# A change to a kernel

A Trainium2 kernel in raw Bass. Each change is traced through the code before it is run; then its result is given, and at the end why.

## The inputs

From the reference program:

~~~python
D_MODEL = 1024
BATCH = 1
SEQ = 256
DEPTH = 2
GRID_W = 64
CTX_LEN = 256
HEAD_DIM = 64
BLOCK = 128
WINDOW = 128
ROPE_BASE = 10000.0
NORM_EPS = 1e-6
NEG_INF = -1e30
N_BRANCH = 4
BRANCH_WIDTH = 256
RW_HEADS = 4
RW_WIDTH = RW_HEADS * HEAD_DIM
RW_DECAY_LORA = 64
RW_AAA_LORA = 64
RW_MV_LORA = 32
RW_GATE_LORA = 128
RW_GN_EPS = 64e-5
SW_HEADS = 4
SW_KV_HEADS = 2
MLA_HEADS = 4
MLA_NOPE = 64
MLA_ROPE = 32
MLA_V = 64
MLA_Q_RANK = 256
MLA_KV_RANK = 128
GA_HEADS = 4
GA_KV_HEADS = 2
D_FF = 3584
N_EXPERTS = 8
TOP_K = 2
D_FF_EXPERT = 3584
MOE_BLOCK = 128
IN_WIDTHS = (4 * RW_WIDTH,
             SW_HEADS * HEAD_DIM, SW_KV_HEADS * HEAD_DIM, SW_KV_HEADS * HEAD_DIM,
             MLA_Q_RANK, MLA_KV_RANK, MLA_ROPE,
             GA_HEADS * HEAD_DIM, GA_KV_HEADS * HEAD_DIM, GA_KV_HEADS * HEAD_DIM,
             N_BRANCH * D_MODEL)
kernel_name = 'hybrid_flow_backbone'
~~~

The reference program's inputs, by name, type and shape:

~~~text
x: float32 [1, 256, 1024]
c: float32 [1, 1024]
ctx: float32 [1, 256, 1024]
c_ctx: float32 [1024]
w_mod: float32 [2, 1024, 6144]
b_mod: float32 [2, 6144]
norm1: float32 [2, 1024]
norm2: float32 [2, 1024]
w_in: float32 [2, 1024, 6560]
w_branch: float32 [2, 4, 256, 1024]
w_out: float32 [2, 1024, 1024]
rw_mu: float32 [2, 2, 1024]
rw_w0: float32 [2, 2, 256]
rw_w1: float32 [2, 2, 256, 64]
rw_w2: float32 [2, 2, 64, 256]
rw_a0: float32 [2, 2, 256]
rw_a1: float32 [2, 2, 256, 64]
rw_a2: float32 [2, 2, 64, 256]
rw_v0: float32 [1, 256]
rw_v1: float32 [1, 256, 32]
rw_v2: float32 [1, 32, 256]
rw_g1: float32 [2, 256, 128]
rw_g2: float32 [2, 128, 256]
rw_k_k: float32 [2, 256]
rw_k_a: float32 [2, 256]
rw_r_k: float32 [2, 256]
rw_ln_w: float32 [2, 256]
rw_ln_b: float32 [2, 256]
sw_sink: float32 [2, 4]
mla_q_norm: float32 [2, 256]
mla_w_uq: float32 [2, 256, 384]
mla_kv_norm: float32 [2, 128]
mla_w_ukv: float32 [2, 128, 512]
ga_q_norm: float32 [2, 64]
ga_k_norm: float32 [2, 64]
ffn_w1: float32 [1, 1024, 3584]
ffn_w3: float32 [1, 1024, 3584]
ffn_w2: float32 [1, 3584, 1024]
moe_router: float32 [1, 1024, 8]
moe_w1: float32 [1, 8, 1024, 3584]
moe_w3: float32 [1, 8, 1024, 3584]
moe_w2: float32 [1, 8, 3584, 1024]
final_norm: float32 [1024]
~~~

## The kernel

This version passes the check below. Parts that the changes do not touch are left out, as marked.

~~~python
import numpy as np
import concourse.bass as bass
from concourse import mybir
from contextlib import ExitStack
P = 128
D = 1024
KD = D // P
CTX = 256
LAT = 256
TOK = CTX + LAT
DEPTH = 2
UW = 2048
UC = UW // KD
RING = 4
MOE_RING = 7
HALF = UW // 2
CH = 128
NCH = TOK // CH
HD = 64
EXPERTS = 8
FF = 3584
FT = FF // P
PAIRS = FF // UC
SLOTS = 128
# ... lines 25 to 30 stand in the diff
LARGEST = BIG_PASSES[0]
LAST_TURN = 2
# ... lines 33 to 55 left out
CN = {}
_n = 0
# ... lines 58 to 64 stand in the diff
FIRST_CN = CN["heads"]
PROJ_UNITS, MERGE_UNITS, OUT_UNITS = 10, 20, 4
# ... lines 67 to 110 left out
QC, KC, VC, PTB = 20, 24, 28, 34
# ... lines 112 to 125 left out
        rows, cols = key
# ... lines 127 to 131 left out
    def tick(self, sem, *step):
        by = 1 + self.left_out.pop(sem.name, 0)
        self.count[sem.name] = self.count.get(sem.name, 0) + by
        self.marks[step] = (sem.name, self.count[sem.name])
        return sem, by
# ... lines 137 to 144 left out
def backbone(nc, wstream, small, vecs, consts, router, xin, out, known):
# ... lines 146 to 148 left out
    with ctx:
        def sb(name, shape, dt=F32):
            return ctx.enter_context(nc.sbuf_tensor(name, shape, dt))
        def sem(name):
            return ctx.enter_context(nc.semaphore(name))
# ... lines 154 to 173 left out
        half = sb("half", [P, 2, 2, NCH])
# ... lines 175 to 186 left out
        bank = [ctx.enter_context(nc.psum_tensor(f"bank{i}", [P, TOK], F32)) for i in range(8)]
        unit_loaded = [sem(f"unit_loaded{i}") for i in range(RING)]
        moe_loaded = [sem(f"moe_loaded{i}") for i in range(MOE_RING)]
# ... lines 190 to 194 left out
        products = sem("products")
# ... lines 196 to 198 left out
        tick = book.tick
        by_name = {s.name: s for s in (unit_used, products, vectors, scalars, pooled)}
        def done(*step):
            name, value = book.known.get(step, ("products", 1))
            return by_name[name], value
# ... lines 204 to 207 left out
        def C(name, n=128, at=0):
            return cn[:, CN[name] + at:CN[name] + at + n]
        def S(name, at=0, n=128):
            return sm[:, SM[name] + at:SM[name] + at + n]
        def rows(h):
            return slice(HD * (h % 2), HD * (h % 2) + HD)
# ... lines 214 to 284 left out
        ftm = T(0, 4).rearrange("p a b -> p (a b)").rearrange("p (t d) -> p t d", t=2)
        acc = T(4, 4).rearrange("p a b -> p (a b)").rearrange("p (k t) -> p k t", k=KD)
        def part(name, shape, at):
            return nc.alloc_sbuf_tensor_at(name, shape, F32R, offset=at)
# ... lines 289 to 292 left out
        more = T(25, 12).rearrange("p a b -> p (a b)").rearrange("p (s w) -> p s w", s=MOE_RING - RING)
# ... lines 294 to 299 left out
                   "gates": (split_tiles("h_high_gates", 8), h_low),
# ... lines 301 to 313 left out
        def moe_slot(q):
            s = q % MOE_RING
            r = (DENSE_UNITS + s) % RING
            return (ring[:, r, :], ring_low[:, r, :]) if s < RING else (more[:, s - RING, :], more_low[:, s - RING, :])
# ... lines 318 to 324 left out
        xh = part("tokens_high", [P, KD, SLOTS], tile_at(8))
        xl = part("tokens_low", [P, KD, SLOTS], tile_at(10))
        gh = part("hidden_high", [P, FT, SLOTS], tile_at(14))
        xs = nc.alloc_sbuf_tensor_at("tokens", [P, KD, SMALL], F32, offset=tile_at(8))
        gs = nc.alloc_sbuf_tensor_at("hidden", [P, FT, SMALL], F32, offset=tile_at(14))
        gl = part("hidden_low", [P, FT, SLOTS], hT_at)
        def order_room(name, shape, at, dt=F32):
# ... lines 332 to 335 left out
        count8, place8, room8, more8, until8, since8, left8 = (
# ... lines 337 to 344 left out
        ys = part("y_rows_high", [P, D], tile_at(21))
        yl = part("y_rows_low", [P, D], tile_at(41))
        slot_gate = rs[:, 0:1]
# ... lines 348 to 360 stand in the diff
        by_name.update({s.name: s for s in (more_products, more_scalars, more_vectors)})
        e_products, e_scalars, e_vectors = sem("e_products"), sem("e_scalars"), sem("e_vectors")
        moe_used = sem("moe_used")
        half_out, half_added = sem("half_out"), sem("half_added")
# ... lines 365 to 367 left out
        def in_pass(i, *step):
            name, value = book.known.get(step, ("e_products", 1))
            s = by_name[name]
# ... lines 371 to 376 stand in the diff
            return PAIRS * (i - (sum(b < i for b in BIG_PASSES) if isinstance(i, int) else len(BIG_PASSES)))
# ... lines 378 to 388 left out
        def _(sp):
# ... lines 390 to 457 left out
        def _(pe):
            def mm(o, lhsT, rhs, first=True, last=True):
                return nc.tensor.matmul(o, lhsT, rhs, start=first, stop=last)
# ... lines 461 to 1214 left out
            mm(bank[6][:, 16:24], C("ones"), picked[:, 0, :], True, False)
            mm(bank[6][:, 16:24], C("ones"), picked[:, 1, :], False, True).then_inc(*tick(products, "ranks"))
            turn_tokens(0)
            turn_tokens(1)
            def gather_tokens(b, slots):
                for k in range(4):
                    for t in range(2):
                        ins = mm(bank[b][:, k * slots:(k + 1) * slots], ftm[:, t, (4 * b + k) * P:(4 * b + k + 1) * P],
                                 pm[:, 0, t, 0:slots], t == 0, t == 1)
                return ins
# ... lines 1225 to 1248 stand in the diff
                kind = "wide" if wide else "small"
                slots_next = SLOTS if wide_next else SMALL
                to = slice(0, SLOTS if wide else SMALL)
                full = isinstance(i, int) and i == LARGEST
                def here(*step):
                    return in_pass(i, kind, *step)
                def before(*step):
                    return in_pass(i - 1, *step)
# ... lines 1257 to 1289 stand in the diff
                    ins.then_inc(*tick(e_products, kind, "hidden turned", p))
                def scatter_last(g):
                    if g < 2:
                        pe.wait_ge(*before("y kept", g))
                        pe.wait_ge(*before("gathered low" if wide else "gathered kept", g))
# ... lines 1295 to 1323 stand in the diff
                        if not wide and b == 0 and p >= 2:
# ... lines 1325 to 1332 stand in the diff
                    if p == 3:
                        for g in range(2, 4):
                            scatter_last(g)
                    if p == 5:
                        pe.wait_ge(*here("gates picked"))
# ... lines 1338 to 1341 left out
                            ins = nc.tensor.transpose(bank[0][:, t * P:(t + 1) * P], pm[:, 0, t, :], C("ident"))
                        ins.then_inc(*tick(e_products, kind, "gates turned"))
                        if full:
                            pe.wait_ge(*done("more gates picked"))
                            pe.wait_ge(*here("added", 3))
                            for t in range(2):
                                mm(bank[1][:, LAT:LAT + 2], pm2[:, 1, t, :], C("ones", 2), t == 0, t == 1)
                            for t in range(2):
                                ins = nc.tensor.transpose(bank[1][:, t * P:(t + 1) * P], pm2[:, 0, t, :], C("ident"))
                            ins.then_inc(*tick(more_products, "more gates turned"))
                pe.wait_ge(*here("tokens picked"))
                for b in range(2):
                    pe.wait_ge(*(here("added", 3) if b else here("gates kept")))
                    if full and b:
                        pe.wait_ge(*done("more gates kept"))
                    gather_tokens(b, slots_next).then_inc(*tick(e_products, kind, "gathered", b))
# ... lines 1358 to 1373 stand in the diff
                                                   for n in range(2) for c in range(2)])
                    else:
                        by_unit(2 * PAIRS + q,
# ... lines 1377 to 1391 stand in the diff
                    pe.wait_ge(*done("square", ("final",), k))
# ... lines 1393 to 1395 left out
            pe.sem_inc(e_products, per_pass(e_products))
            pe.sem_inc(moe_used, MOE_UNITS)
            pe.wait_ge(*done("first picked"))
            for b in range(2):
                for t in range(2):
                    pe.wait_ge(*done("tokens kept", 2 * t + b))
                gather_tokens(b, SMALL).then_inc(*tick(products, "first gathered", b))
            for i in range(BIG_PASSES[-1] + 1):
                expert_pass(i, i + 1 in BIG_PASSES)
            with pe.Fori(BIG_PASSES[-1] + 1, EXPERTS) as i:
                expert_pass(i)
# ... lines 1407 to 1423 left out
        def _(act):
            act.dma_start(cn[:, 0:FIRST_CN], consts[:, 0:FIRST_CN]).then_inc(const_loaded, 16)
            def f(o, i, func, **kw):
                return nc.scalar.activation(o, i, func, **kw)
# ... lines 1428 to 1843 left out
            def expert_pass(i, wide_next=False):
# ... lines 1845 to 1849 left out
                def here(*step):
                    return in_pass(i, kind, *step)
                def before(*step):
                    return in_pass(i - 1, *step)
                def keep(o, src, after, *name):
                    act.wait_ge(*here(*after))
                    f(o, src, ACT.Copy).then_inc(*tick(e_scalars, kind, *name))
# ... lines 1857 to 1871 left out
                def keep_hidden(p):
                    keep((gh if wide else gs)[:, 2 * p:2 * p + 2, :],
                         bank[5 - 3 * (p % 2)][:, 0:LAT].rearrange("p (k t) -> p k t", k=2)[:, :, to], ("hidden turned", p),
                         "hidden kept", p)
# ... lines 1876 to 1880 left out
                def second_half(p):
                    act.wait_ge(*here("spent", 2 * p + 1))
                    if p >= 2:
                        act.wait_ge(*here("hidden", p - 2))
                    f(halves_of[p % 2], bank[3 + p % 2][SMALL:SLOTS, :], ACT.Copy).then_inc(half_out, 1)
                def small_gate(p):
# ... lines 1887 to 1927 stand in the diff
                        keep(ptg[:, :], bank[0][:, 0:LAT], ("gates turned",), "gates kept")
                        if full:
                            act.wait_ge(*done("more gates turned"))
                            f(slot_gate2, bank[1][:, LAT:LAT + 1], ACT.Copy)
                            f(ptg2[:, :], bank[1][:, 0:LAT], ACT.Copy).then_inc(*tick(more_scalars, "more gates kept"))
                for b in range(2):
                    slots_next = SLOTS if wide_next else SMALL
                    act.wait_ge(*here("spent", 2 * PAIRS - 1))
                    keep((xh if wide_next else xs)[:, 4 * b:4 * b + 4, :], bank[b][:, 0:4 * slots_next].rearrange("p (k t) -> p k t", k=4), ("gathered", b),
# ... lines 1937 to 1952 stand in the diff
                        act.wait_ge(*here("spent", MOE_UNITS - 1))
                        for n in range(2):
# ... lines 1955 to 1963 stand in the diff
                pass_end(e_scalars, kind)
            for b in range(2):
                act.wait_ge(*done("first gathered", b))
# ... lines 1967 to 1983 left out
        def _(dve):
# ... lines 1985 to 1990 left out
            def chain(ins):
                fresh[0] += 1
                ins.then_inc(*tick(vectors, "chain", fresh[0]))
                own()
# ... lines 1995 to 2303 left out
                step(vx.tensor_tensor(FG_of[n % 2][:, 0], DD[:, 1], mask("eye64"), ALU.add), "F1", l, n)
# ... lines 2305 to 2350 left out
                step(vx.tensor_tensor(FG_of[n % 2][:, 1], DD[:, 0], mask("eye64"), ALU.add), "G1", l, n)
# ... lines 2352 to 2544 left out
            for l in range(DEPTH):
# ... lines 2546 to 2563 left out
                if l == 0:
                    at = LAYER_START[l]
                    weights_low(at + FFN_AT + 4)
                    def hidden_low(k):
                        dve.wait_ge(*done("hidden high", l, k))
                        step(vx.tensor_tensor(hid_low[:, k, :], T(k), hid_high[:, k % 4, :].bitcast(F32), ALU.subtract),
                             "hidden low", l, k)
# ... lines 2571 to 2575 left out
                        step(vx.tensor_tensor(T(t), T(28 + t % 2), bank[4 + t % 4][:], ALU.mult), "hidden", l, t)
# ... lines 2577 to 2587 left out
                            add_square(("n1", 1), t - 1, slice(0, TOK))
# ... lines 2589 to 2602 stand in the diff
            def slot_parts(wide):
                return [(slice(0, SLOTS), C("iota", SLOTS))] if wide else \
# ... lines 2605 to 2633 left out
            def order_experts():
                vx.memset(over_f[:], 0.0)
                chain(vx.scalar_tensor_tensor(left8[:], count8[:], 8.0, C("lane8", 8), ALU.mult, ALU.subtract))
                chain(vx.tensor_scalar(left8[:, 0:1], left8[:, 0:1], 16.0 * TOK, None, ALU.add))
                chain(vx.tensor_tensor(over8[:], by_rows_of(left8[:], 8), by_columns_of(left8[:], 8), ALU.is_gt))
                chain(vx.reduce_sum(place8[:], over8[:], AX.X))
# ... lines 2640 to 2646 stand in the diff
                for n in (2, 3):
                    chain(vx.scalar_tensor_tensor(more8[:], left8[:], n * SMALL + 0.5, more8[:], ALU.is_gt, ALU.add))
# ... lines 2649 to 2656 left out
                chain(vx.tensor_tensor(chosen[:, 0:n, :], by_rows_of(place8[:], n), by_columns_of(C("place", n), n),
                                       ALU.is_equal))
            def choose_again():
                n, m = EXPERTS - 1, AGAIN + 1
                chain(vx.tensor_tensor(chosen[:, n:n + m, :], by_rows_of(until8[:], m), by_columns_of(C("iota", m), m),
                                       ALU.is_gt))
                chain(vx.tensor_tensor(chosen_of[:, n:n + m, :], by_rows_of(since8[:], m), by_columns_of(C("iota", m), m),
                                       ALU.is_le))
# ... lines 2665 to 2674 left out
                chain(vx.scalar_tensor_tensor(shift_of[:], C("iota", m), float(SMALL), shift_of[:], ALU.mult, ALU.add))
# ... lines 2676 to 2702 left out
            def expert_pass(i, wide_next=False):
                wide = not is_small(i)
                first = isinstance(i, int) and i == 0
                full = isinstance(i, int) and i == LARGEST
                kind = "wide" if wide else "small"
                slots_next = SLOTS if wide_next else SMALL
                book.again(e_vectors)
                def here(*step):
                    return in_pass(i, kind, *step)
                def before(*step):
                    return in_pass(i - 1, *step)
                def low(q):
                    if not wide or not AHEAD <= q < MOE_UNITS:
# ... lines 2716 to 2721 stand in the diff
                    add_rows(g).then_inc(*tick(e_vectors, kind, "added", g))
                def hidden_low(p):
                    if not wide:
                        book.leave_out(e_vectors)
                        return
                    dve.wait_ge(*here("hidden kept", p))
                    vx.tensor_tensor(gl[:, 2 * p:2 * p + 2, :], bank[5 - 3 * (p % 2)][:, 0:LAT].rearrange("p (k t) -> p k t", k=2),
                                     gh[:, 2 * p:2 * p + 2, :].bitcast(F32), ALU.subtract)\
                        .then_inc(*tick(e_vectors, kind, "hidden low", p))
                def hidden(p):
# ... lines 2732 to 2736 left out
                def add_half(p):
                    dve.wait_ge(half_out, small_turn(i) + (p + 1))
                    vx.tensor_tensor(halves_of[p % 2], halves_of[p % 2], bank[3 + p % 2][0:SMALL, :], ALU.add)\
                        .then_inc(half_added, 1)
                def small_hidden(p):
                    dve.wait_ge(*here("silu", p))
                    if p >= 2:
# ... lines 2744 to 2793 stand in the diff
                    if p == 2:
                        pick_gates(i).then_inc(*tick(e_vectors, kind, "gates picked"))
                        if full:
                            pick_more_gates().then_inc(*tick(more_vectors, "more gates picked"))
# ... lines 2798 to 2801 left out
                    if p == 9:
                        dve.wait_ge(*here("gates turned"))
                        pick_tokens(i + 1, wide_next).then_inc(*tick(e_vectors, kind, "tokens picked"))
                        if isinstance(i, int) and i + 1 == LARGEST:
                            pick_more().then_inc(*tick(more_vectors, "more tokens picked"))
                for b in range(2):
                    if not wide_next:
                        book.leave_out(e_vectors)
                        continue
                    dve.wait_ge(*here("gathered kept", b))
                    dve.wait_ge(*here("hidden", PAIRS - 1))
# ... lines 2813 to 2836 stand in the diff
                    half_of = slice(n * 512, (n + 1) * 512)
                    vx.scalar_tensor_tensor(yl[:, half_of], bank[6 + n][:], slot_gate,
# ... lines 2839 to 2850 stand in the diff
            for i in range(BIG_PASSES[-1] + 1):
# ... lines 2852 to 2877 left out
    def put(tiles):
        nonlocal n
        k, _, w = tiles.shape
        for b in range(2):
            stream[n].reshape(P, 2, KD, P)[:, b, :k, :max(0, min(P, w - b * P))] = tiles[:, :, b * P:b * P + P].transpose(1, 0, 2)
        n += 1
# ... lines 2884 to 2905 left out
        gates = w_in[l].reshape(KD, P, -1)[:, :, 2464:]
# ... lines 2907 to 2936 left out
        wide = e[i, :2 * PAIRS].reshape(PAIRS, 2, P, KD // 2, 2, UC)
# ... lines 2938 to 2976 left out
    tokens = np.concatenate([ctx[0], x[0]], 0)
# ... lines 2978 to 2981 left out
def constants():
    cn = np.zeros((P, NCN), np.float32)
    def put(name, m):
        cn[:m.shape[0], CN[name]:CN[name] + m.shape[1]] = m
# ... lines 2986 to 2997 left out
    put("eye64", np.tile(np.eye(HD), (2, 1)))
# ... lines 2999 to 3011 left out
    put("cos64", np.tile(np.cos(a), (4, 1)))
    put("sin64", np.tile(np.sin(a), (4, 1)))
    put("rot64", np.kron(np.eye(2), turn(HD)))
    a = angles(32)
    put("cos96", np.concatenate([np.ones((HD, LAT)), np.tile(np.cos(a), (2, 1))]))
    put("sin96", np.concatenate([np.zeros((HD, LAT)), np.tile(np.sin(a), (2, 1))]))
# ... lines 3018 to 3022 left out
    band = np.where(np.abs(q - k) <= 128, 0.0, NEG)
# ... lines 3024 to 3029 stand in the diff
    put("sel", ((row % 32 == place % 2) & (row // 32 % 2 == place // 2)) * 1.0)
# ... lines 3031 to 3037 left out
    for _ in range(2):
# ... lines 3039 to 3046 left out
~~~

## The check

Each version is built for the chip and then run in the instruction-level simulator with its race detector on. The run must end, and the outputs must be finite and agree with the reference within bounds. A version can fail by a data race, a semaphore race, a deadlock, NaN or inf, wrong values, a read of memory that it has not written, or a refusal by the build. The simulator fills memory that was never written with NaN and refuses most reads of bytes that still belong to an earlier tile.

## Change 1, to the kernel above

~~~diff
--- before.py
+++ after.py
@@ -25,6 +25,7 @@
 MOE_UNITS = 3 * PAIRS
 AHEAD = 3
 SMALL = SLOTS // 2
+MORE = SLOTS // 4
 BIG_PASSES = (1, 3)
 BIG_PLACES = (1, 2)
 PLACE_OF_PASS = (1, 3, 2, 4, 5, 6, 7)
@@ -58,7 +59,7 @@
 for _name, _w in (("ones", 128), ("sel", 4), ("ident", 128), ("heads", 128), ("rot64", 128), ("rot96", 128), ("tri", 128),
                   ("cos64", 256), ("sin64", 256), ("cos96", 256), ("sin96", 256), ("band", 512),
                   ("strict0", 128), ("strict1", 128), ("incl0", 128), ("incl1", 128),
-                  ("near0", 64), ("near1", 64), ("far0", 64), ("far1", 64), ("eye64", 64), ("iota", 256), ("lane8", 8), ("sel8", 8), ("place", 7)):
+                  ("near0", 64), ("near1", 64), ("far0", 64), ("far1", 64), ("eye64", 64), ("iota", 256), ("lane8", 8), ("sel8", 8), ("place", 7), ("fold", MORE)):
     CN[_name] = _n
     _n += _w
 NCN = _n
@@ -348,13 +349,13 @@
         pm = T(23).rearrange("p (g t s) -> p g t s", g=2, t=2)
         ptg = part("slot_rows", [P, LAT], tile_at(24))
         past_layers, past_tables = vfirst_at, (cn_at + 4 * CN["sin64"] + 31) // 32 * 32
-        gh2 = part("more_hidden", [P, FT, SLOTS], past_layers)
-        ptg2 = part("more_slot_rows", [P, LAT], past_layers + 4 * FT * SLOTS)
-        ghid2 = nc.alloc_sbuf_tensor_at("more_ghid", [P, UC], F32, offset=past_layers + 4 * (FT * SLOTS + LAT))
-        x2 = part("more_tokens", [P, KD, SLOTS], past_tables)
-        ys2 = part("more_rows_high", [P, D], past_tables)
-        halves2 = nc.alloc_sbuf_tensor_at("more_halves", [P, 2, UW // KD * 2], F32, offset=past_tables + 4 * D)
-        yl2 = part("more_rows_low", [P, D], past_tables + 4 * D)
+        gh2 = nc.alloc_sbuf_tensor_at("more_hidden", [P, FT, MORE], F32, offset=past_layers)
+        gact2 = nc.alloc_sbuf_tensor_at("more_gact", [P, 2, 2, MORE], F32, offset=past_layers + 4 * FT * MORE)
+        ptg2 = part("more_slot_rows", [P, LAT], past_layers + 4 * (FT + 4) * MORE)
+        ys2 = part("more_rows_high", [P, D // 2], past_layers + 4 * ((FT + 4) * MORE + LAT))
+        yl2 = part("more_rows_low", [P, D // 2], past_layers + 4 * ((FT + 4) * MORE + LAT + D // 2))
+        x2 = nc.alloc_sbuf_tensor_at("more_tokens", [P, KD, MORE], F32, offset=past_tables)
+        halves2 = nc.alloc_sbuf_tensor_at("more_halves", [P, 2, 2 * UC], F32, offset=past_tables + 4 * KD * MORE)
         slot_gate2 = rs[:, 1:2]
         pm2 = T(ROWS).rearrange("p (g t s) -> p g t s", g=2, t=2)
         more_products, more_scalars, more_vectors = sem("more_products"), sem("more_scalars"), sem("more_vectors")
@@ -371,6 +372,8 @@
             return s, (i + 1) * per_pass(s) + value
         BOUNDARY = [(name, b) for name in ("y kept", "gathered kept", "gathered low") for b in range(2)] + \
             [(name, q) for name in ("next high", "next low") for q in range(AHEAD - (name == "next low"))]
+        def more_bank(p):
+            return bank[6 + p % 2 if p else 4]
         def is_small(i):
             return not isinstance(i, int) or i not in BIG_PASSES
         def small_turn(i):
@@ -1225,24 +1228,43 @@
             def gather_more():
                 for k in range(KD):
                     for t in range(2):
-                        ins = mm(bank[3][:, k * SMALL:(k + 1) * SMALL], ftm[:, t, k * P:(k + 1) * P], pm2[:, 0, t, 0:SMALL],
+                        ins = mm(bank[3][:, k * MORE:(k + 1) * MORE], ftm[:, t, k * P:(k + 1) * P], pm2[:, 0, t, 0:MORE],
                                  t == 0, t == 1)
                 ins.then_inc(*tick(more_products, "more gathered"))
+            def quarter(g):
+                return slice(g * MORE, (g + 1) * MORE)
+            def more_gate_up(q):
+                p, b = q // 2, q % 2
+                if b == 0 and p >= 3:
+                    pe.wait_ge(*done("more half out", p - 2))
+                for k in range(4):
+                    ins = mm(more_bank(p)[quarter(k), :], x2[:, 4 * b + k, :], moe_slot(q)[0][:, k * TOK:(k + 1) * TOK],
+                             b == 0, b == 1)
+                ins.then_inc(*tick(more_products, "more spent", q))
+            def more_down(q):
+                pe.wait_ge(*done("more hidden", q))
+                for n in range(2):
+                    for c in range(2):
+                        ins = mm(bank[0][quarter(2 * n + c), :], gh2[:, 2 * q + c, :],
+                                 moe_slot(2 * PAIRS + q)[0][:, c * D + n * 512:c * D + n * 512 + 512], q == 0, q == PAIRS - 1)
+                ins.then_inc(*tick(more_products, "more spent", 2 * PAIRS + q))
             def turn_more(p):
-                pe.wait_ge(*done("more hidden", p))
+                pe.wait_ge(*done("more half out", p))
                 if p >= 2:
-                    pe.wait_ge(*done("more hidden low", p - 2))
-                for c in range(2):
-                    ins = nc.tensor.transpose(bank[5 - 3 * (p % 2)][:, LAT + c * P:LAT + (c + 1) * P],
-                                              ghid2[:, c * P:(c + 1) * P], C("ident"))
+                    pe.wait_ge(*in_pass(LARGEST, "wide", "hidden low", p - 2))
+                for j in range(4):
+                    ins = mm(bank[5 - 3 * (p % 2)][:, LAT + j * MORE:LAT + (j + 1) * MORE],
+                             halves2[:, p % 2, j * P:(j + 1) * P], C("fold", MORE))
                 ins.then_inc(*tick(more_products, "more turned", p))
             def scatter_rows(g, more=False):
-                parts = [(ys, ptg), (yl, ptg)] + ([(ys2, ptg2), (yl2, ptg2)] if more else [])
                 for c in range(2):
-                    cols = slice((2 * g + c) * P, (2 * g + c + 1) * P)
-                    for n, (y, rows_at) in enumerate(parts):
-                        ins = mm(bank[g % 2][:, c * LAT:(c + 1) * LAT], y[:, cols], rows_at[:, :], n == 0,
-                                 n == len(parts) - 1)
+                    at = (2 * g + c) * P
+                    half_of, at2 = rows(at // 512), at % 512
+                    parts = [(ys[:, at:at + P], ptg[:, :]), (yl[:, at:at + P], ptg[:, :])]
+                    if more:
+                        parts += [(y[half_of, at2:at2 + P], ptg2[half_of, :]) for y in (ys2, yl2)]
+                    for n, (left, right) in enumerate(parts):
+                        ins = mm(bank[g % 2][:, c * LAT:(c + 1) * LAT], left, right, n == 0, n == len(parts) - 1)
                 return ins
             def expert_pass(i, wide_next=False):
                 wide = not is_small(i)
@@ -1257,33 +1279,42 @@
                 def hidden_ready(p):
                     return here("hidden low" if wide else "hidden kept", p)
                 def small_unit(q, factors):
-                    pe.wait_ge(moe_loaded[q % MOE_RING], i * (16 * MOE_UNITS // MOE_RING) + 16 * (q // MOE_RING + 1))
+                    loaded(q)
                     for o, left, cols, first, last in factors:
                         ins = mm(o, left, moe_slot(q)[0][:, cols], first, last)
                     ins.then_inc(*tick(moe_used, kind, "spent", q))
-                def by_unit(q, factors, low_done, more=(), more_room=()):
+                def by_unit(q, factors, low_done, beside=None):
                     low = moe_slot(q)[1]
                     high = moe_high(q)
                     pe.wait_ge(*(here("high", q) if q >= AHEAD else before("next high", q)))
                     for o, left, cols, first, _ in factors:
                         mm(o, left[0], high[:, cols], first, False)
                         mm(o, left[1], high[:, cols], False, False)
-                    for room_free in more_room:
-                        pe.wait_ge(*room_free)
-                    for o, left, cols, first, _ in more:
-                        mm(o, left, high[:, cols], first, False)
+                    if beside is not None:
+                        beside()
                     pe.wait_ge(*low_done)
                     for o, left, cols, _, last in factors:
                         ins = mm(o, left[0], low[:, cols], False, last)
-                    for o, left, cols, _, last in more:
-                        ins = mm(o, left, low[:, cols], False, last)
                     return ins.then_inc(*tick(moe_used, kind, "spent", q))
+                def loaded(q):
+                    pe.wait_ge(moe_loaded[q % MOE_RING], i * (16 * MOE_UNITS // MOE_RING) + 16 * (q // MOE_RING + 1))
+                def more_ahead(q):
+                    if q < 2 * PAIRS - 2:
+                        loaded(q + 2)
+                        if q + 2 in (2, 4):
+                            pe.wait_ge(*before("y kept", (q + 2) // 2 % 2))
+                        more_gate_up(q + 2)
+                    if 2 * PAIRS <= q < MOE_UNITS - 2:
+                        loaded(q + 2)
+                        more_down(q + 2 - 2 * PAIRS)
                 book.again(moe_used)
                 book.again(e_products)
                 def turn_hidden(p):
                     pe.wait_ge(*here("hidden", p))
                     if p >= 2:
                         pe.wait_ge(*hidden_ready(p - 2))
+                    if full:
+                        pe.wait_ge(*done("more hidden", p))
                     for c in range(2):
                         o, h = bank[5 - 3 * (p % 2)][:, c * P:c * P + to.stop], ghid[to, p % 2, c * P:(c + 1) * P]
                         ins = nc.tensor.transpose(o, h, C("ident")) if wide else mm(o, h, C("ident", SMALL)[to, :])
@@ -1295,29 +1326,28 @@
                     else:
                         pe.wait_ge(*here("added", g - 2))
                     if isinstance(i, int) and i == LARGEST + 1:
-                        pe.wait_ge(*done("more y kept", 1))
+                        pe.wait_ge(*done("more y kept"))
                     scatter_rows(g, isinstance(i, int) and i == LARGEST + 1).then_inc(*tick(e_products, kind, "scattered", g))
                 for p in range(PAIRS):
                     for b in range(2):
                         q = 2 * p + b
                         if q == 0:
                             pe.wait_ge(*before("gathered low" if wide else "gathered kept", 1))
-                            if full:
-                                pe.wait_ge(*done("more tokens low"))
                         if b == 0 and p >= 2:
                             if wide:
                                 pe.wait_ge(*here("hidden", p - 2))
                             else:
                                 pe.wait_ge(half_added, small_turn(i) + (p - 1))
+                        if full and q == 2:
+                            pe.wait_ge(*done("more half out", 0))
                         if wide:
                             by_unit(q, [(bank[3 + p % 2][:], (xh[:, 4 * b + k, :], xl[:, 4 * b + k, :]),
                                          slice(k * TOK, (k + 1) * TOK), b == 0 and k == 0, b == 1 and k == 3)
                                         for k in range(4)],
                                     here("low", q) if q >= AHEAD - 1 else before("next low", q),
-                                    [(bank[6 + p % 2][:], x2[:, 4 * b + k, :], slice(k * TOK, (k + 1) * TOK),
-                                      b == 0 and k == 0, b == 1 and k == 3) for k in range(4)] if full else (),
-                                    () if not full or b else
-                                    [done("more half added", p - 2) if p >= 2 else before("y kept", p)])
+                                    (lambda: more_ahead(q)) if full else None)
+                            if full and b == 0:
+                                turn_more(p)
                         else:
                             small_unit(q, [(bank[3 + p % 2][rows(k), :], xs[:, 4 * b + k, :], slice(k * TOK, (k + 1) * TOK),
                                             b == 0 and k < 2, b == 1 and k >= 2) for k in range(4)])
@@ -1325,8 +1355,6 @@
                             turn_hidden(p - 2)
                     if wide and p or p == PAIRS - 1:
                         turn_hidden(p - 1)
-                    if full and p:
-                        turn_more(p - 1)
                     if p == 1:
                         for g in range(2):
                             scatter_last(g)
@@ -1358,16 +1386,18 @@
                 if isinstance(i, int) and i + 1 == LARGEST:
                     pe.wait_ge(*done("more tokens picked"))
                     gather_more()
+                if full:
+                    pe.wait_ge(*here("gathered low" if wide_next else "gathered kept", 0))
+                    for q in range(2):
+                        loaded(2 * PAIRS + q)
+                        more_down(q)
                 for q in range(PAIRS):
                     if q == 0:
                         pe.wait_ge(*hidden_ready(PAIRS - 5))
                         if full:
-                            pe.wait_ge(*done("more hidden low", PAIRS - 5))
-                            pe.wait_ge(*done("more half added", PAIRS - 1))
+                            pe.wait_ge(*done("more half out", PAIRS - 1))
                     if q >= PAIRS - 4:
                         pe.wait_ge(*hidden_ready(q))
-                        if full:
-                            pe.wait_ge(*done("more hidden low", q))
                     if not wide:
                         small_unit(2 * PAIRS + q, [(bank[6 + n][rows(c), :], gs[:, 2 * q + c, :],
                                                     slice(c * D + n * 512, c * D + n * 512 + 512), q == 0, q == PAIRS - 1)
@@ -1377,15 +1407,15 @@
                                 [(bank[6 + n][:], (gh[:, 2 * q + c, :], gl[:, 2 * q + c, :]),
                                   slice(c * D + n * 512, c * D + n * 512 + 512), q == 0 and c == 0, q == PAIRS - 1 and c == 1)
                                  for c in range(2) for n in range(2)],
-                                here("low", 2 * PAIRS + q),
-                                [(bank[n][:], gh2[:, 2 * q + c, :],
-                                  slice(c * D + n * 512, c * D + n * 512 + 512), q == 0 and c == 0, q == PAIRS - 1 and c == 1)
-                                 for c in range(2) for n in range(2)] if full else (),
-                                [here("gathered low" if wide_next else "gathered kept", b) for b in range(2)] if full and q == 0 else ())
+                                here("low", 2 * PAIRS + q), (lambda: more_ahead(2 * PAIRS + q)) if full else None)
                     if q == LAST_TURN:
                         turn_hidden(PAIRS - 1)
-                        if full:
-                            turn_more(PAIRS - 1)
+                if isinstance(i, int) and i + 1 == LARGEST:
+                    pe.wait_ge(half_added, small_turn(i) + PAIRS)
+                    pe.wait_ge(*done("more tokens kept"))
+                    for q in range(2):
+                        pe.wait_ge(moe_loaded[q], (i + 1) * (16 * MOE_UNITS // MOE_RING) + 16)
+                        more_gate_up(q)
                 pass_end(e_products, kind)
             def final_sums(some):
                 for k in some:
@@ -1887,41 +1917,36 @@
                     act.wait_ge(half_added, small_turn(i) + (p + 1))
                     f(gact[to, p % 2, :], halves_of[p % 2][:, 0:UC], ACT.Silu).then_inc(*tick(e_scalars, kind, "silu", p))
                 def more_half(p):
+                    act.wait_ge(*done("more spent", 2 * p + 1))
+                    if p >= 2:
+                        act.wait_ge(*done("more turned", p - 2))
+                    f(halves2[:, p % 2, :], more_bank(p)[:], ACT.Copy).then_inc(*tick(more_scalars, "more half out", p))
+                def more_gate(p):
+                    act.wait_ge(*done("more turned", p))
                     if p >= 2:
                         act.wait_ge(*done("more hidden", p - 2))
-                    f(halves2[0:SMALL, p % 2, :], bank[6 + p % 2][SMALL:SLOTS, :], ACT.Copy)\
-                        .then_inc(*tick(more_scalars, "more half out", p))
-                def more_gate(p):
-                    act.wait_ge(*done("more half added", p))
-                    f(halves2[0:SMALL, p % 2, 0:UC], halves2[0:SMALL, p % 2, 0:UC], ACT.Silu)\
-                        .then_inc(*tick(more_scalars, "more silu", p))
-                def keep_more(p):
-                    act.wait_ge(*done("more turned", p))
-                    f(gh2[:, 2 * p:2 * p + 2, 0:SMALL],
-                      bank[5 - 3 * (p % 2)][:, LAT:TOK].rearrange("p (k t) -> p k t", k=2)[:, :, 0:SMALL], ACT.Copy)\
-                        .then_inc(*tick(more_scalars, "more hidden kept", p))
+                    f(gact2[:, p % 2, :, :], bank[5 - 3 * (p % 2)][:, LAT:LAT + 2 * MORE].rearrange("p (c t) -> p c t", c=2),
+                      ACT.Silu).then_inc(*tick(more_scalars, "more silu", p))
                 f(es[:, 2:3], V("eps"), ACT.Silu)
                 for p in range(PAIRS):
+                    if full:
+                        more_half(p)
                     high(2 * p + AHEAD)
                     if wide:
+                        if full:
+                            more_gate(p)
                         gate(p)
-                        if full:
-                            more_half(p)
                     else:
                         if p >= 2:
                             keep_hidden(p - 2)
                         second_half(p)
+                    if full and p:
+                        keep_hidden(p - 1)
                     high(2 * p + AHEAD + 1)
                     if not wide:
                         small_gate(p)
-                    if full:
-                        more_gate(p)
-                    if full and p:
-                        act.wait_ge(*done("more turned", p - 1))
-                    if wide and p or p == PAIRS - 1:
+                    if wide and p and not full or p == PAIRS - 1 and not wide:
                         keep_hidden(p - 1)
-                    if full and p:
-                        keep_more(p - 1)
                     if p == 5:
                         act.wait_ge(*here("gates turned"))
                         f(slot_gate, bank[0][:, LAT:LAT + 1], ACT.Copy)
@@ -1937,16 +1962,12 @@
                          "gathered kept", b)
                 if isinstance(i, int) and i + 1 == LARGEST:
                     act.wait_ge(*done("more gathered"))
-                    f(x2[:, :, 0:SMALL], bank[3][:].rearrange("p (k t) -> p k t", k=KD), ACT.Copy)\
+                    f(x2[:, :, :], bank[3][:, 0:KD * MORE].rearrange("p (k t) -> p k t", k=KD), ACT.Copy)\
                         .then_inc(*tick(more_scalars, "more tokens kept"))
                 for q in range(2 * PAIRS + AHEAD, MOE_UNITS):
                     high(q)
                     if q == 2 * PAIRS + AHEAD + LAST_TURN:
-                        if full:
-                            act.wait_ge(*done("more turned", PAIRS - 1))
                         keep_hidden(PAIRS - 1)
-                        if full:
-                            keep_more(PAIRS - 1)
                 for q in range(AHEAD):
                     if q == AHEAD - 1:
                         act.wait_ge(*here("gates kept"))
@@ -1955,9 +1976,7 @@
                             f(ys[:, n * 512:(n + 1) * 512], bank[6 + n][:], ACT.Copy, scale=slot_gate)\
                                 .then_inc(*tick(e_scalars, kind, "y high", n))
                         if full:
-                            for n in range(2):
-                                f(ys2[:, n * 512:(n + 1) * 512], bank[n][:], ACT.Copy, scale=slot_gate2)\
-                                    .then_inc(*tick(more_scalars, "more y high", n))
+                            f(ys2[:, :], bank[0][:], ACT.Copy, scale=slot_gate2).then_inc(*tick(more_scalars, "more y high"))
                     next_high(q)
                 act.wait_ge(*(here("next high", AHEAD - 1) if wide_next else here("y high", 1)))
                 f(es[:, 3:4], V("eps"), ACT.Copy).then_inc(*tick(e_scalars, kind, "pass left"))
@@ -2589,14 +2608,14 @@
                     weights_low(LAYER_START[1] + 1)
             def pick_more():
                 for t in range(2):
-                    for at in (0, SMALL):
-                        ins = vx.tensor_scalar(pm2[:, 0, t, at:at + SMALL], C("iota", SMALL, SLOTS),
+                    for at in range(0, SLOTS, MORE):
+                        ins = vx.tensor_scalar(pm2[:, 0, t, at:at + MORE], C("iota", MORE, SLOTS),
                                                pass_rank[:, t, LARGEST:LARGEST + 1], None, ALU.is_equal)
                 return ins
             def pick_more_gates():
                 for t in range(2):
-                    for at in (0, SMALL):
-                        ins = vx.tensor_scalar(pm2[:, 1, t, at:at + SMALL], C("iota", SMALL, SLOTS),
+                    for at in range(0, SLOTS, MORE):
+                        ins = vx.tensor_scalar(pm2[:, 1, t, at:at + MORE], C("iota", MORE, SLOTS),
                                                pass_rank[:, t, LARGEST:LARGEST + 1], pass_gate[:, t, LARGEST:LARGEST + 1],
                                                ALU.is_equal, ALU.mult)
                 return ins
@@ -2640,7 +2659,7 @@
             def rooms():
                 chain(vx.tensor_scalar(room8[:], place8[:], BIG_PLACES[0] - 0.5, float(SLOTS - SMALL), ALU.is_gt, ALU.mult))
                 chain(vx.scalar_tensor_tensor(room8[:], place8[:], BIG_PLACES[-1] + 0.5, room8[:], ALU.is_lt, ALU.mult))
-                chain(vx.tensor_scalar(more8[:], place8[:], float(BIG_PLACES[0]), float(SMALL), ALU.is_equal, ALU.mult))
+                chain(vx.tensor_scalar(more8[:], place8[:], float(BIG_PLACES[0]), float(MORE), ALU.is_equal, ALU.mult))
                 chain(vx.tensor_tensor(room8[:], room8[:], more8[:], ALU.add))
                 chain(vx.tensor_tensor(left8[:], count8[:], room8[:], ALU.subtract))
                 chain(vx.tensor_scalar(more8[:], left8[:], SMALL + 0.5, None, ALU.is_gt))
@@ -2716,6 +2735,8 @@
                         book.leave_out(e_vectors)
                         return
                     dve.wait_ge(*here("high", q))
+                    if full:
+                        dve.wait_ge(*done("more spent", q))
                     rest(q).then_inc(*tick(e_vectors, kind, "low", q))
                 def add_last(g):
                     dve.wait_ge(*here("scattered", g))
@@ -2744,50 +2765,35 @@
                         dve.wait_ge(*here("hidden turned", p - 2))
                     vx.tensor_tensor(ghid[0:SMALL, p % 2, :], gact[0:SMALL, p % 2, :], halves_of[p % 2][:, UC:2 * UC],
                                      ALU.mult).then_inc(*tick(e_vectors, kind, "hidden", p))
-                def add_more(p):
-                    dve.wait_ge(*done("more half out", p))
-                    vx.tensor_tensor(halves2[0:SMALL, p % 2, :], halves2[0:SMALL, p % 2, :], bank[6 + p % 2][0:SMALL, :],
-                                     ALU.add).then_inc(*tick(more_vectors, "more half added", p))
                 def more_hidden(p):
                     dve.wait_ge(*done("more silu", p))
-                    if p:
-                        dve.wait_ge(*done("more turned", p - 1))
-                    vx.tensor_tensor(ghid2[0:SMALL, :], halves2[0:SMALL, p % 2, 0:UC], halves2[0:SMALL, p % 2, UC:2 * UC],
+                    vx.tensor_tensor(gh2[:, 2 * p:2 * p + 2, :], gact2[:, p % 2, :, :],
+                                     bank[5 - 3 * (p % 2)][:, LAT + 2 * MORE:LAT + 4 * MORE].rearrange("p (c t) -> p c t", c=2),
                                      ALU.mult).then_inc(*tick(more_vectors, "more hidden", p))
-                def more_hidden_low(p):
-                    dve.wait_ge(*done("more hidden kept", p))
-                    vx.tensor_tensor(gh2[:, 2 * p:2 * p + 2, SMALL:SLOTS],
-                                     bank[5 - 3 * (p % 2)][:, LAT:TOK].rearrange("p (k t) -> p k t", k=2)[:, :, 0:SMALL],
-                                     gh2[:, 2 * p:2 * p + 2, 0:SMALL].bitcast(F32), ALU.subtract)\
-                        .then_inc(*tick(more_vectors, "more hidden low", p))
-                if full:
-                    vx.memset(ghid2[SMALL:SLOTS, :], 0.0)
                 if wide:
                     dve.wait_ge(*before("next high", AHEAD - 1))
+                    if full:
+                        dve.wait_ge(*done("more spent", AHEAD - 1))
                     rest(AHEAD - 1).then_inc(*tick(e_vectors, kind, "low", AHEAD - 1))
                 else:
                     book.leave_out(e_vectors)
                 for p in range(PAIRS):
                     low(2 * p + AHEAD)
                     if wide:
+                        if full:
+                            more_hidden(p)
                         hidden(p)
-                        if full:
-                            add_more(p)
                     else:
                         if p >= 2:
                             hidden_low(p - 2)
                         add_half(p)
+                    if full and p:
+                        hidden_low(p - 1)
                     low(2 * p + AHEAD + 1)
                     if not wide:
                         small_hidden(p)
-                    if full and p:
-                        dve.wait_ge(*done("more hidden kept", p - 1))
-                    if wide and p or p == PAIRS - 1:
+                    if wide and p and not full or p == PAIRS - 1 and not wide:
                         hidden_low(p - 1)
-                    if full:
-                        if p:
-                            more_hidden_low(p - 1)
-                        more_hidden(p)
                     if p in (1, 3):
                         add_last(p - 1)
                         add_last(p)
@@ -2813,24 +2819,17 @@
                     vx.tensor_tensor(xl[:, 4 * b:4 * b + 4, :], bank[b][:].rearrange("p (k t) -> p k t", k=4),
                                      xh[:, 4 * b:4 * b + 4, :].bitcast(F32), ALU.subtract)\
                         .then_inc(*tick(e_vectors, kind, "gathered low", b))
-                if isinstance(i, int) and i + 1 == LARGEST:
-                    dve.wait_ge(*done("more tokens kept"))
-                    vx.tensor_tensor(x2[:, :, SMALL:SLOTS], bank[3][:].rearrange("p (k t) -> p k t", k=KD),
-                                     x2[:, :, 0:SMALL].bitcast(F32), ALU.subtract)\
-                        .then_inc(*tick(more_vectors, "more tokens low"))
                 for q in range(2 * PAIRS + AHEAD, MOE_UNITS):
                     low(q)
                     if q == 2 * PAIRS + AHEAD + LAST_TURN:
-                        if full:
-                            dve.wait_ge(*done("more hidden kept", PAIRS - 1))
                         hidden_low(PAIRS - 1)
-                        if full:
-                            more_hidden_low(PAIRS - 1)
                 for q in range(AHEAD - 1):
                     if not wide_next:
                         book.leave_out(e_vectors)
                         continue
                     dve.wait_ge(*here("next high", q))
+                    if isinstance(i, int) and i + 1 == LARGEST:
+                        dve.wait_ge(*done("more spent", q))
                     rest(q).then_inc(*tick(e_vectors, kind, "next low", q))
                 for n in range(2):
                     dve.wait_ge(*here("y high", n))
@@ -2839,12 +2838,9 @@
                                             ys[:, half_of].bitcast(F32), ALU.mult, ALU.subtract)\
                         .then_inc(*tick(e_vectors, kind, "y kept", n))
                 if full:
-                    for n in range(2):
-                        dve.wait_ge(*done("more y high", n))
-                        half_of = slice(n * 512, (n + 1) * 512)
-                        vx.scalar_tensor_tensor(yl2[:, half_of], bank[n][:], slot_gate2,
-                                                ys2[:, half_of].bitcast(F32), ALU.mult, ALU.subtract)\
-                            .then_inc(*tick(more_vectors, "more y kept", n))
+                    dve.wait_ge(*done("more y high"))
+                    vx.scalar_tensor_tensor(yl2[:, :], bank[0][:], slot_gate2, ys2[:, :].bitcast(F32), ALU.mult,
+                                            ALU.subtract).then_inc(*tick(more_vectors, "more y kept"))
                 dve.wait_ge(*here("y kept", 1))
                 vx.memset(mx[:, 3:4], 0.0)
                 pass_end(e_vectors, kind)
@@ -3024,6 +3020,7 @@
     put("band", np.concatenate([band[:P], band[P:]], 1))
     put("iota", np.tile(np.arange(256.0), (P, 1)))
     put("sel8", (row % 32 == np.arange(8)[None, :]) * 1.0)
+    put("fold", np.tile(np.eye(MORE), (P // MORE, 1)))
     put("place", np.tile(np.array(PLACE_OF_PASS, np.float64), (P, 1)))
     put("lane8", np.tile(np.arange(8.0), (P, 1)))
     place = np.arange(4)[None, :]
~~~

### Trace

1. The diff, in order.
- `MORE` = 128//4 = 32. A "fold" table of 32 columns joins `cn`.
- `gh2`, `gact2`, `ptg2`, `ys2`, `yl2` go at `past_layers`; `x2`, `halves2` at `past_tables`.
- `more_bank(p)`: bank 4 for p=0, else 6 or 7.
- PE: `gather_more`, `more_gate_up`, `more_down`, `turn_more`, `scatter_rows` and `by_unit(beside)` change; units 0 and 1 move to the end of pass 0, and `more_down(0..1)` comes before the down loop.
- ACT: `more_half`, `more_gate`; `keep_hidden(p - 1)` moves before `high(2p+4)` when full.
- DVE: picks in four strips, `rooms`, new waits on "more spent", `more_hidden`; `hidden_low(p - 1)` moves before `low(2p+4)` when full.
- Host: `put("fold", ...)`.

2. Space. At `past_layers` the old total is 3584+256+256 = 4096 words. The new one is 896+128+256+512+512 = 2304. At `past_tables` the old total is 2048 words and the new one 256+1024 = 1280. From "sin64" (word 1028) this ends near word 2312, below "iota" (3140) and "fold" (3419). `cn` grows by 128 bytes.

3. Shapes. `gather_more` fills 8×32 = 256 columns of bank 3, and `x2` reads exactly those. `more_gate_up` writes quarters 0..3 of a bank, K=128, M=32, N=512. Each quarter starts at b=0 and stops at b=1. The Trainium skill's PSUM page puts `first_mm` clearing at bank × quadrant, so the four groups do not clear one another. `turn_more` contracts 128 partitions of `halves2` with "fold", giving [128, 32] at columns 256+32j; j=0,1 are gate, j=2,3 up. `more_hidden` multiplies SBUF `gact2` by one PSUM operand, which is legal.

4. `more_down` leaves output half n on partitions 64n..64n+63 as two partial sums. `scatter_rows` contracts that half: g=0,1 use rows 0–63, g=2,3 rows 64–127. `pm2` repeats the 32 slots four times, so `ptg2` and `slot_gate2` agree with every quarter. Ranks 128..159 match `float(MORE)` in `rooms`. Whether the later small passes absorb the extra overflow lies in lines left out.

5. Bank reuse. Bank 4 before `more_gate_up(0)`: `half_added, small_turn(i) + PAIRS`. Bank 3 before pass 1: "more tokens kept". Bank 4 at q=2 of the full pass: "more half out", 0. Banks 7 and 6: "y kept" 1 and 0 at units 2 and 4. p=3 on bank 7: "more half out", 1. Bank 0 before `more_down(0)`: "gathered kept", 0. Banks 6 and 7 before the down sums: "more half out", 13. Banks 2 and 5: `turn_hidden(p)` waits for "more hidden", p, so neither ACT nor DVE reads while it writes. These hold.

6. Raw weights. DVE's `rest(q)` now waits for "more spent", q. Unit 2 is issued inside `by_unit(0)`, before its `low_done`, so DVE's `rest(AHEAD - 1)` can proceed. For p=1, `more_gate_up(3)` goes inside `by_unit(1)`, ACT's `more_half(1)` follows, and `turn_more(1)` comes after `by_unit(2)`. The last trip has `more_gate_up(27)` in `by_unit(25)`. No cycle appears in the printed waits.

7. Does the moved `hidden_low` keep its semaphore value? `tick` does `self.marks[step] = (sem.name, self.count[sem.name])`, and `in_pass` looks up `book.known.get(step)` with `kind` but no pass number. Pass 1 (full) and pass 3 both use kind "wide". Pass 3 is traced later, so its mark is the one left.

8. Order of `e_vectors` ticks for p ≥ 1. Pass 3: `low(2p+3)`, `hidden(p)`, `low(2p+4)`, `hidden_low(p-1)`. Pass 1: `low(2p+3)`, `hidden(p)`, `hidden_low(p-1)`, `low(2p+4)`. Call the last two values N and N+1. The marks say low = N, hidden low = N+1, while pass 1 reaches N at `hidden_low(p-1)` and N+1 at `low(2p+4)`. The removed code had one order for every wide pass. So in pass 1 `here("low", 2p+4)` is met one increment early. ACT's "hidden kept" and "high" swap likewise if `high` ticks `e_scalars`; its body is left out.

9. Does another wait cover the early one? DVE's `hidden_low(p-1)` waits for "hidden kept" p-1, whose inflated mark would mean `high(2p+4)` has finished, so DVE's following `low(2p+4)` would be safe. On PE, `turn_more(p+1)` waits for `in_pass(LARGEST, "wide", "hidden low", p - 1)` = N+1, which in pass 1 is really `low(2p+4)`. It comes before `by_unit(2p+4)`. For p=1: `turn_more(2)` covers `low(6)` before `by_unit(6)`. For p=6: `turn_more(7)` covers `low(16)`. For p=12: `turn_more(13)` covers `low(28)`.

10. The last trip, p=13: unit 30. There is no `turn_more(14)`. DVE issues `low(29)`, `more_hidden(13)`, `hidden(13)`, `hidden_low(12)`, `low(30)`. PE reaches `by_unit(30)` at q=2 of the down loop and waits `here("low", 30)` = N, met in pass 1 by `hidden_low(12)`.

11. PE's other waits before that read include these: `turn_hidden(12)` waits for hidden 12, hidden low 10 and "more hidden" 12; "tokens picked" comes from DVE's p=9; the gathers wait for "gates kept", "added" 3 and "more gates kept"; "gathered kept" from ACT, after "spent" 27; `more_down(0..4)` wait for "more hidden" up to 4; q=0 waits for hidden low 9 and "more half out" 13; `low(28)` and `low(29)` precede. `turn_hidden(13)` follows `by_unit(30)`. None requires `low(30)` to have completed.

12. The conflict: DVE's `rest(30)`, which may start only after "more spent", 30 (`more_down(2)`, inside `by_unit(28)`), produces the low part that PE's `mm(o, left[0], low[:, cols], ...)` reads. The engines are synchronized only by semaphores, as the Trainium skill's architecture page states, so no order exists. In time DVE may well finish first, since units 28 and 29 still occupy PE; a detector working by order would still report it. Whether the book's left-out lines compare marks between passes cannot be seen; the printed `tick` simply overwrites.

13. Remaining places. `lambda: more_ahead(q)` is called at once, so q is current. "fold" is F32 against F32 `halves2`. `turn_hidden(13)` at `LAST_TURN` keeps the same tick order in both wide passes. No further fault is found.

14. Forecast: the likeliest failure is a data race in pass 1 on the low part of unit 30, caused by two wide passes with different tick orders sharing one table of marks. Wrong values are possible only if the timing slips; the race report should come first.

Verdict before the run: it fails with a data race (chance of passing: 24 in 100).

### Result

The version deadlocked.

~~~text
DeadlockException: Deadlock detected!
simulate(): machine quiescent with 41 timeline(s) still parked — deadlock:
  core 0 I-15716: parked on SemWait { wait: SyncWait { sync_type: semaphore, id: 132, ant_name: Some("e_vectors"), wait_mode: sem_ge_imm, wait_value: Some(218), wait_reg: None }, receive_overhead_ns: 29 }
  core 0 I-21266: parked on SemWait { wait: SyncWait { sync_type: semaphore, id: 127, ant_name: Some("more_products"), wait_mode: sem_ge_imm, wait_value: Some(44), wait_reg: None }, receive_overhead_ns: 4 }
  core 0 I-25935: parked on SemWait { wait: SyncWait { sync_type: semaphore, id: 127, ant_name: Some("more_products"), 
~~~

## Trying a fix

Step 8 found the swapped ticks; its wait chain also closes a cycle. With a likely 80 ticks a pass, 218 is 2*80+58, the mark of "hidden low", 11. Pass 3 reaches 58 there; pass 1 reaches 57, and 58 only at `low(28)`. So PE is likely parked in `turn_more(13)`. Counting `more_products`, with "more gates turned" between p=5 and p=6, gives 44 for "more turned", 13: ACT in `more_gate(13)`. The third line is cut before its value, likely DVE in `low(28)` waiting for "more spent", 28, which is 45 and comes from `more_down(0)`, behind `turn_more(13)`. The line `if full and p:` set it off. Every wide pass needs one order; the early one must stay, since `low(28)` needs later PE work. ACT's `keep_hidden` has the same slip.

~~~diff
--- before.py
+++ after.py
@@ -1941,10 +1941,10 @@
                             keep_hidden(p - 2)
                         second_half(p)
-                    if full and p:
+                    if wide and p:
                         keep_hidden(p - 1)
                     high(2 * p + AHEAD + 1)
                     if not wide:
                         small_gate(p)
-                    if wide and p and not full or p == PAIRS - 1 and not wide:
+                    if not wide and p == PAIRS - 1:
                         keep_hidden(p - 1)
                     if p == 5:
@@ -2788,10 +2788,10 @@
                             hidden_low(p - 2)
                         add_half(p)
-                    if full and p:
+                    if wide and p:
                         hidden_low(p - 1)
                     low(2 * p + AHEAD + 1)
                     if not wide:
                         small_hidden(p)
-                    if wide and p and not full or p == PAIRS - 1 and not wide:
+                    if not wide and p == PAIRS - 1:
                         hidden_low(p - 1)
                     if p in (1, 3):
~~~

Passes 1 and 3 now tick alike, so "hidden low", 11 is reached before `low(28)`; PE can go on to `more_down(0)` and free DVE. The race on unit 30 closes too. Tick totals and space stay equal. In pass 3 `keep_hidden(p - 1)` needs only unit 2p+1, so no cycle is expected. The risk is a second fault hidden so far, such as the left-out overflow arithmetic or a bank race. Chance of passing: 80 in 100.

The patched version passed the check.

The run confirms that one order for both wide passes ends the deadlock; the patched version was not run on a chip. It cures the fault and keeps change 1. Pass 3 gives up its old order, in which `high` and `low` of unit 2p+4 came first; a mark per pass would be another place to mend. The ACT hunks were not tested alone, and that ACT has the same slip rests on the body of `high` there, which is left out. The forecast's "needs only unit 2p+1" is false: `turn_hidden` also has `pe.wait_ge(*here("hidden", p))`. The 80 ticks and the engine of each parked line rest partly on left-out lines.

## Why change 1 failed

A wait for a count names no instruction: it is met by whichever increment reaches that count. The rule comes from the printed `tick`, which keeps one mark per step name, and from `in_pass`, which uses that mark for both wide passes. A reordered increment therefore changes what the wait stands for, and the new instruction's own waits join the chain. Before the change both wide passes had one order, and `low` had no "more spent" wait, so it did not depend on later PE work. A chip would hang too: the Trainium skill's hang page names unsatisfiable semaphore waits.

The trace in hindsight. Step 9 went wrong. It wrote "For p=12: `turn_more(13)` covers `low(28)`" and counted that as protection, without asking what `low(28)` waits for. `more_ahead` has no branch for q=26, since 26 < 26 and 28 <= 26 are both false, so the producer comes later in PE's own program than the waiter.

Step 12 quoted the "more spent" wait for unit 30 but did not carry it back to unit 28. Step 6's "No cycle appears in the printed waits" used the nominal step names, before step 8 shifted the values, and was not revisited.

Steps 7 and 8 hold. Step 10's early wait at unit 30 also follows from the marks: `low(30)` is 61, which pass 1 reaches at `hidden_low(12)`. This run never got there, so step 14's "the race report should come first" was false. The uniform order of the patched version removes that early wait as well.

To carry over. When two passes share one table of semaphore values and a change reorders the increments in one of them, recompute which instruction meets each wait. Then follow that instruction's own waits to see whether their producer comes later in the waiting engine's program.
